# A change to a kernel

A Trainium2 kernel in raw Bass. Each change is traced through the code before it is run; then its result is given, and at the end why.

## The inputs

From the reference program:

~~~python
D_MODEL = 1024
BATCH = 1
SEQ = 256
DEPTH = 1
PLE_DIM = 256
N_DIFF_HEADS = 8
DIFF_HEAD_DIM = 64
DIFF_V_DIM = 2 * DIFF_HEAD_DIM
N_RET_HEADS = 4
RET_KEY_DIM = 128
RET_VAL_DIM = 2 * RET_KEY_DIM
D_FF = 4 * D_MODEL
Q_BLOCK = 128
RET_CHUNK = 128
EPS = 1e-6
DIFF_QK_W = N_DIFF_HEADS * 2 * DIFF_HEAD_DIM
DIFF_V_W = N_DIFF_HEADS * DIFF_V_DIM
RET_QK_W = N_RET_HEADS * RET_KEY_DIM
RET_V_W = N_RET_HEADS * RET_VAL_DIM
IN_SPLITS = (DIFF_QK_W, DIFF_QK_W, DIFF_V_W,
             RET_QK_W, RET_QK_W, RET_V_W, RET_V_W,
             D_MODEL, D_MODEL)
D_IN = sum(IN_SPLITS)
D_MIX = D_MODEL
MLA_HEADS = 8
MLA_NOPE = 64
MLA_ROPE = 32
MLA_V = 64
MLA_Q_RANK = 384
MLA_KV_RANK = 256
ROPE_BASE = 10000.0
MOBA_HEADS = 8
MOBA_HEAD_DIM = 64
MOBA_BLOCK = 256
MOBA_TOPK = 3
D_FF_2 = 2816
FFN_RES = 0.5
NEG_INF = -1e30
IN_SPLITS_2 = (MLA_Q_RANK, MLA_KV_RANK, MLA_ROPE,
             MOBA_HEADS * MOBA_HEAD_DIM, MOBA_HEADS * MOBA_HEAD_DIM, MOBA_HEADS * MOBA_HEAD_DIM)
def setup_inputs(seed=0):
    out = dict(first_inputs(seed))
    for name, value in second_inputs(seed + 1).items():
        if name != "x":
            out[name + "_2"] = value
    return out
def setup_inputs(seed=0):
    import zlib
    import numpy as np
    out = dict(_drawn_inputs(seed))
    spreads = {}
    factors = {'g_mix': 2.747,
     'lam_k1': 4.012,
     'lam_q2': 4.191,
     'g_diff_sub': 6.138,
     'g_ret_sub': 8.0,
     'g_mlp': 3.106,
     'g_ple': 200.0,
     'ffn1_norm_2': 6.52,
     'mix_norm_2': 6.453,
     'mla_q_norm_2': 8.0,
     'mla_kv_norm_2': 8.0,
     'ffn2_norm_2': 7.572,
     'final_norm_2': 20.45}
    for name, (base, spread) in spreads.items():
        noise = np.random.default_rng([zlib.crc32(name.encode()), seed]).standard_normal(out[name].shape)
        drawn = base * np.exp(spread * noise) if base else spread * noise
        out[name] = __import__('jax').numpy.asarray(drawn.astype(out[name].dtype))
    for name, factor in factors.items():
        out[name] = (out[name] * factor).astype(out[name].dtype)
    return out
~~~

## The kernel

This version passes the check below. Parts that the changes do not touch are left out, as marked.

~~~python
import math
from contextlib import ExitStack
import numpy as np
import concourse.bass as bass
from concourse import mybir
P = 128
D, TB, SEQ = 1024, 2, 256
KT = D // P
EPS = 1e-6
BIG = 1e30
RAW_SLOTS, HI_SLOTS = 6, 4
UNIT = 2048
HALF = 512
LINE = 2048
WARM = (7, 4)
DH, DHD = 8, 64
# ... lines 17 to 19 left out
IN_CB = 16
FF2 = 2816
SUB = 256
MH, NOPE, ROPE, MV = 8, 64, 32, 64
QR, KVR = 384, 256
BH, BD = 8, 64
MQ = NOPE + ROPE
UNITS = [("in", 32), ("bd", 4), ("br", 4), ("out", 4), ("ff", 32), ("pl", 1), ("pg", 4),
         ("f1", 33), ("in2", 10), ("uq", 2), ("ukv", 1), ("o2", 4), ("f2", 33)]
U0, _n = {}, 0
for _name, _count in UNITS:
    U0[_name] = _n
# ... lines 32 to 35 left out
O2_ROWS = (2, 3, 0, 1)
CB_IN2, CB_UQ, CB_UKV = IN_CB, IN_CB + len(IN2), IN_CB + len(IN2) + 2
ACC = {name: n for n, name in enumerate(["bd", "br", "out", "ff", "pg", "f1", "o2", "f2"])}
NORMS = ["mix", "mlp", "ple", "mid", "ffn1", "mix2", "ffn2", "final"]
NORM_X = {"mlp": "out", "ple": "ff", "mid": "pg", "mix2": "f1", "ffn2": "o2", "final": "f2"}
SQ = {item: n for n, item in enumerate(
# ... lines 42 to 48 left out
        return 4 * (KVR + ROPE)
    if U0["uq"] <= u < U0["ukv"]:
        return 3 * QR
    return UNIT
# ... lines 53 to 62 stand in the diff
            order += [("rv", k - 12)]
    order += [("ya", 0, 1)]
    order += [("ya", 1, h) for h in range(2)]
    order += [("yr", tb, h) for tb in range(TB) for h in range(2)]
    order += [("m", tb, h) for tb in range(TB) for h in range(2)]
    order += [("mlp", tb, h) for tb in range(TB) for h in range(2)]
    order += [("p",)]
    order += [("ff", i, tb) for i in range(DFF // HALF) for tb in range(TB)]
    order += [("ple", tb, h) for tb in range(TB) for h in range(2)]
    order += [("ffn1", tb, h) for tb in range(TB) for h in range(2)]
    order += [("f1", i, tb) for i in range(FF2 // SUB) for tb in range(TB)]
    order += [("mix2", tb, h) for tb in range(TB) for h in range(2)]
# ... lines 75 to 84 stand in the diff
def score_maps():
    order = [("d", 0, 0), ("d", 0, 1)]
    for k in range(6, IN_CB):
        if k - 5 < DH:
            order += [("d", k - 5, 0), ("d", k - 5, 1)]
        if 11 <= k < 15:
            order += [("r", k - 11)]
    order += [("b", h) for h in range(BH)] + [("l", h) for h in range(MH)]
    return {name: n for n, name in enumerate(order)}
WB, SM = work_batches(), score_maps()
SRC = {name: 4 * n for n, name in enumerate(["ya", "m", "final"])}
GAIN = {"c": 32, "final": 48}
X_SUM = {"mlp": "out", "ple": "ff", "ffn1": "pg", "mix2": "f1", "ffn2": "o2"}
X_HALF = {name: TB * n for n, name in enumerate(X_SUM)}
COLUMN = {"mix": 0, "mlp": 32, "ple": 40, "ffn1": 48, "mid": 56, "mix2": 64, "ffn2": 72, "yr": 80}
BLOCKS = 4
SOFT = {("d", h, c): 2 * h + c for h in range(DH) for c in range(2)}
SOFT.update({("b", h): 2 * DH + h for h in range(BH)})
SOFT.update({("l", h): 2 * DH + BH + h for h in range(MH)})
SPLIT, LOW, _n, _m = {}, {}, 0, 0
for _name in WB:
# ... lines 106 to 108 left out
    elif _name[0] in ("p", "ya", "m", "ff", "f1", "f2", "cq", "ckv", "cat"):
# ... lines 110 to 113 left out
def two_blocks(nc, x_d, p_d, g_mix, w_in, lam_q1, lam_k1, lam_q2, lam_k2, g_diff, g_ret, w_bd, w_br, w_out,
# ... lines 115 to 146 left out
    hA = [sb(f"hA_{s}", [P, KT, SEQ], f32r) for s in ("hi", "lo")]
    hB = [sb(f"hB_{s}", [P, KT, SEQ], f32r) for s in ("hi", "lo")]
    x = sb("x", [P, TB, D])
    src = sb("src", [P, TB, D])
# ... lines 151 to 167 left out
    qaT, kaT, va, qrT, krT, vr, gr, ga, yr, sT0, sT1 = lay(
# ... lines 169 to 172 left out
    qk_tm = lay(named["yr"], ("qk_tm0", [P, TB, HALF]), ("qk_tm1", [P, TB, HALF]))
# ... lines 174 to 184 left out
    (mq_tm, mk_tm, mv, mqT, mkT, cq, ckv, q_tm, k_tm, v_tm, qT, kT, pos_k, posdist, kr) = lay(
        arena, ("mq_tm", [P, TB, 512]), ("mk_tm", [P, TB, 512]), ("mv", [P, TB, 512]), ("mqT", [P, 4, SEQ]),
        ("mkT", [P, 4, SEQ]), ("cq", [P, TB, QR]), ("ckv", [P, TB, KVR + ROPE]),
        ("q_tm", [P, TB, MH, MQ]), ("k_tm", [P, TB, MH, MQ]), ("v_tm", [P, TB, MH, MV]),
        ("qT", [MQ, MH, SEQ]), ("kT", [MQ, MH, SEQ]), ("pos_k", [P, SEQ]), ("posdist", [P, 384]),
        ("kr", [P, TB, ROPE]))
# ... lines 191 to 198 left out
    bank = [ctx.enter_context(nc.psum_tensor(f"bank{i}", [P, HALF], f32)) for i in range(8)]
# ... lines 200 to 202 left out
    score = lambda name: bank[4 + SM[name] % 2]
# ... lines 204 to 215 left out
    unit_used = sem("unit_used")
# ... lines 217 to 231 left out
    proj_done, proj_out = sem("proj_done"), sem("proj_out")
    acc_done, acc_out = sem("acc_done"), sem("acc_out")
    up_done, act_ready, up_out = sem("up_done"), sem("act_ready"), sem("up_out")
    score_done, score_out = sem("score_done"), sem("score_out")
# ... lines 236 to 244 left out
    csq, c_src = sem("csq"), sem("c_src")
# ... lines 246 to 256 left out
    def _(sp):
        def load(u, pieces, turns=0):
            if u >= RAW_SLOTS:
                sp.wait_ge(unit_used, u - RAW_SLOTS + 1 + 12 * turns)
# ... lines 261 to 292 left out
        for cb in range(IN_CB):
# ... lines 294 to 330 left out
        for n, (c0, cols) in enumerate(IN2):
# ... lines 332 to 336 left out
        for n, j in enumerate(O2_ROWS):
            wide(U0["o2"] + n, w_out2, 2 * j * P)
        gated(U0["f2"], w_g2, w_u2, w_d2)
        for n in range(2 * TB):
            tb, cols = n // 2, slice(n % 2 * HALF, (n % 2 + 1) * HALF)
            sp.wait_ge(src_ready, SRC["final"] + n + 1)
            sp.dma_start(out_d[tb * P:(tb + 1) * P, cols], src[:, tb, cols]).then_inc(out_done, 16)
        sp.wait_ge(out_done, 16 * 2 * TB)
    def rows_of(name):
# ... lines 346 to 351 stand in the diff
            tb, k0, n, pair = name[2], 0 if kind == "ff" else 2 * (name[1] % 2), 4 if kind == "ff" else 2, fT
        elif kind == "cq":
            tb, k0, n, pair = name[1], 0, 3, cT
        else:
            tb, k0, n, pair = name[1], 4 * name[2], 4, hB if kind in ("ya", "m", "ple") else hA
        return ([t[:, k0:k0 + n, tb * P:(tb + 1) * P] for t in pair],
                b[:, 0:n * P].rearrange("p (k t) -> p k t", t=P))
    def rotate(engine, link, v, out, t, cos, sin):
        half = ROPE // 2
        link(engine.tensor_tensor(t[..., 0:half], v[..., half:ROPE], sin[..., 0:half], ALU.mult))
        link(engine.tensor_tensor(t[..., half:ROPE], v[..., 0:half], sin[..., half:ROPE], ALU.mult))
# ... lines 363 to 365 left out
    def _(pe):
        def product(outs, h, kt, tb, u, col):
            hi, lo = (t[:, kt, tb * P:(tb + 1) * P] for t in h)
            spans = [(o, slice(col + n * HALF, col + n * HALF + o.shape[-1])) for n, o in enumerate(outs)]
# ... lines 370 to 372 left out
        def products(outs, h, kt0, n, tb, u, cols, first, last, du=0, t0=0, operand=None):
            if u > 1:
                pe.wait_ge(lo_ready, u + 1 + du)
            for t in range(t0, n):
# ... lines 377 to 385 left out
                for m, (o, a, w) in enumerate(todo):
                    mm = pe.matmul(o, a, w, start=first and t == 0 and m < len(outs),
                                   stop=last and t == n - 1 and m >= len(todo) - len(outs))
            return mm
# ... lines 390 to 392 left out
        def turn(name, blocks, dw=0):
            work_free(WB[name], dw)
            col = 0
            for blk in blocks:
                rows, cols = blk.shape[0], blk.shape[-1]
                mm = pe.transpose(work(name)[0:cols, col:col + rows], blk, ident)
                col += rows
            mm.then_inc(work_done, 1)
        def turned(name, dw=0):
            n = WB[name]
            pe.wait_ge(work_out[n % 2], n // 2 + 1 + dw)
        def block_ready(name, n):
            if n < BLOCKS - 1:
                pe.wait_ge(norm_lo, LOW[name] + n + 1)
            else:
                turned(name)
        def turn_rows(name, buf, tb, halves=range(2)):
            for h in halves:
# ... lines 411 to 416 left out
                turn((name, tb, h), [buf[:, tb, (4 * h + j) * P:(4 * h + j + 1) * P] for j in range(4)])
        def src_turn(name, tb):
            turn_rows(name, x if name in X_SUM else src, tb)
        def narrow_block(out, name, u, tb, cols, middle=None):
            for j in range(2):
                mm = products([out], hA, 4 * j, 4, tb, u + j, cols, j == 0, j == 1, operand=name)
                if tb:
                    mm.then_inc(unit_used, 1)
                if middle and j == 0:
                    middle()
            return mm
        def scores(name, q, k, h):
            m, b = SM[name], score(name)
            if m >= 2:
# ... lines 431 to 440 stand in the diff
            pe.matmul(b[:, 0:cols], a[:, 0:P], v[0], start=True, stop=True)
            pe.matmul(b[:, cols:2 * cols], a[:, P:2 * P], v[0], start=True, stop=False)
            pe.matmul(b[:, cols:2 * cols], a[:, 2 * P:384], v[1], start=False, stop=True).then_inc(work_done, 1)
        def diff_turn(h):
            pe.wait_ge(comb_ready, h + 1)
            w = L[:, SOFT["d", h, 1] % 4, :]
            turn(("a", h), [w[:, j * P:(j + 1) * P] for j in range(3)])
        def diff_out(h):
            pe.wait_ge(proj_out, 12)
            turned(("a", h))
            apply_weights(("v", h), aT[h % 2], [va[:, tb, h * P:(h + 1) * P] for tb in range(TB)], P)
        def ret_scores(h):
            if h == 0:
                turned(("qk", 6, 1))
                turned(("qk", 7, 1))
            pe.wait_ge(score_out, SM["r", h] - 1)
            b = score(("r", h))
            pe.matmul(b[:, 0:SEQ], krT[:, h, 0:P], qrT[:, h, :], start=True, stop=True)
            pe.matmul(b[:, SEQ:384], krT[:, h, P:SEQ], qrT[:, h, P:SEQ], start=True, stop=True)\
              .then_inc(score_done, 1)
        def ret_out(h):
            pe.wait_ge(score_out, SM["r", h] + 1)
            pe.wait_ge(proj_out, 20)
            apply_weights(("rv", h), sT[h % 2], [vr[:, tb, h * RV:(h + 1) * RV] for tb in range(TB)], RV)
        def mix_turn(tb, half):
            pe.wait_ge(x_in[2 * tb + half], 16)
# ... lines 467 to 472 stand in the diff
        pe.wait_ge(zeros_ready, 1)
        warm_up(WARM[0])
        pe.wait_ge(ident_in, 16)
        for cb in range(IN_CB):
            u = U0["in"] + 2 * cb
            if cb >= 2:
                pe.wait_ge(proj_out, 2 * cb - 2)
            if cb == 0:
# ... lines 481 to 485 left out
                products(sums[0], hA, 0, 2, 0, 0, HALF, True, False, operand="mix")
                mix_turn(1, 0)
                products(sums[0], hA, 0, 4, 0, 0, HALF, False, False, t0=2, operand="mix")
                mix_turn(0, 1)
                products(sums[1], hA, 0, 4, 1, 0, HALF, True, False, operand="mix").then_inc(unit_used, 1)
                products(sums[0], hA, 4, 2, 0, 1, HALF, False, False, operand="mix")
                mix_turn(1, 1)
                products(sums[0], hA, 4, 4, 0, 1, HALF, False, True, t0=2, operand="mix").then_inc(proj_done, 1)
                products(sums[1], hA, 4, 4, 1, 1, HALF, False, True, operand="mix").then_inc(unit_used, 1)
            else:
                for j in range(2):
                    for tb in range(TB):
                        mm = products([proj(cb, tb)[:, :]], hA, 4 * j, 4, tb, u + j, HALF, j == 0, j == 1)
# ... lines 499 to 509 stand in the diff
                pe.wait_ge(g_in[2], 48)
                gain_turn(2)
            if cb == 5:
                pe.wait_ge(g_ready, 2)
                turned(("qk", 3, 0))
                turned(("qk", 3, 1))
                diff_scores(0)
            if 6 <= cb < 14:
# ... lines 518 to 531 stand in the diff
                pe.wait_ge(acc_out, n - 1 + tb)
        def unit(h, u0, j, tb, operand):
            return products([acc(tb, c)[:, :] for c in range(2)], h, 2 * j, 2, tb, u0 + j, D, j == 0, j == 3,
                            operand=operand if operand in COLUMN else None)
        def square_product(name, h, u0, operand, before=None, steps=()):
            steps = dict(steps)
            for tb in range(TB):
                acc_free(name, tb)
                for j in range(4):
                    if j % 2 == 0 and operand not in COLUMN:
                        turned((operand, tb, j // 2))
                    if j == 0 and before:
                        before(tb)
                    mm = unit(h, u0, j, tb, operand)
                    if tb:
                        mm.then_inc(unit_used, 1)
                    elif j == 3:
                        mm.then_inc(acc_done, 1)
# ... lines 550 to 554 left out
        pe.wait_ge(proj_out, 2 * IN_CB)
        square_product("bd", hB, U0["bd"], "ya",
                       steps={(0, 1): lambda: src_turn("ya", 1), (1, 1): lambda: yr_turn(0)})
        square_product("br", hA, U0["br"], "yr", steps={(0, 1): lambda: yr_turn(1), (1, 2): lambda: src_turn("m", 0)})
# ... lines 559 to 563 left out
        def ff_turn(name, i, done, cols, di=0, blocks=range(TB)):
            for tb in blocks:
                pe.wait_ge(up_out, done - 1 + tb + 2 * di)
                turn((name, i, tb), [act_f[:, tb, j * P:(j + 1) * P] for j in range(cols // P)], di)
        def ff_up(u, name, i, steps, cols, du=0, di=0):
            for j in range(2):
                for tb in range(TB):
                    if j == 0:
                        pe.wait_ge(up_out, 2 * steps - 1 + tb + 2 * di)
                    mm = products([up(tb)[:, :]], hA, 4 * j, 4, tb, u + j, HALF, j == 0, j == 1, du)
                    if j and tb == 0:
                        mm.then_inc(up_done, 1)
                mm.then_inc(unit_used, 1)
# ... lines 577 to 581 left out
        turn(("p",), [p_sb[:, tb, k * P:(k + 1) * P] for k in range(2) for tb in range(TB)])
        def relu_step(i, r=0, start=False):
            v = U0["ff"] + 2 + 4 * (i - 1)
            ff_up(v, "ff", i, i, HALF, 12 * r, 3 * r)
            for j in range(2):
                for tb in range(TB):
                    if j == 0:
                        turned(("ff", i - 1, tb), 3 * r)
                    if start and j == 0:
                        acc_free("ff", tb)
                    mm = products([acc(tb, c)[:, :] for c in range(2)], fT, 2 * j, 2, tb, v + 2 + j, D,
                                  start and j == 0, False, 12 * r)
                mm.then_inc(unit_used, 1)
# ... lines 595 to 600 left out
        def ple_product(tb):
            if tb:
                pe.wait_ge(pl_out, 1)
            turned(("p",))
            mm = products([bank[4 + c][:, :] for c in range(2)], pT, 0, 2, tb, U0["pl"], D, True, True)
            mm.then_inc(unit_used if tb else pl_done, 1)
        ple_product(0)
        for tb in range(TB):
            turned(("ff", last, tb))
            for j in range(2):
                mm = products([acc(tb, c)[:, :] for c in range(2)], fT, 2 * j, 2, tb, u + 30 + j, D, False, j == 1)
                if tb:
                    mm.then_inc(unit_used, 1)
            if tb == 0:
                mm.then_inc(acc_done, 1)
# ... lines 616 to 620 left out
        def gated(name, norm, base):
            u, n = U0[name], FF2 // SUB
            ff_up0(u, norm)
            def down(v, i, tb, r=0, first=False, last=False):
                turned((name, i, tb), 4 * r)
                return products([acc(tb, c)[:, :] for c in range(2)], fT, 2 * (i % 2), 2, tb, v, D, first, last,
                                12 * r)
            def step(i, r=0):
                v = u + 2 + 3 * (i - 1)
                ff_up(v, name, i, base + i, SUB, 12 * r, 4 * r)
                for tb in range(TB):
                    if i == 1:
                        acc_free(name, tb)
                    mm = down(v + 2, i - 1, tb, r, i == 1)
                mm.then_inc(unit_used, 1)
# ... lines 636 to 645 left out
            ff_turn(name, i, 2 * (base + n), SUB, blocks=(1,))
            down(v + 3, i, 0, last=True).then_inc(acc_done, 1)
            down(v + 2, i - 1, 1).then_inc(unit_used, 1)
            if name == "f1":
# ... lines 650 to 668 stand in the diff
            b = work(name)
            work_free(WB[name])
            for h in (2 * j, 2 * j + 1):
                turned((kind + "a", h))
                v = [mv[:, tb, h * BD:(h + 1) * BD] if kind == "b" else v_tm[:, tb, h, :] for tb in range(TB)]
                a, c = aT[h % 2], h % 2 * 2 * BD
                pe.matmul(b[:, c:c + BD], a[:, 0:P], v[0], start=True, stop=True)
# ... lines 676 to 681 stand in the diff
                pe.wait_ge(proj_out, 2 * cb - 2)
            if n == 0:
                pe.wait_ge(acc_out, 2 * ACC["f1"] + 1)
                narrow_block(proj(cb, 0)[:, :], "mix2", u, 0, cols, lambda: src_turn("mix2", 1))\
# ... lines 686 to 688 left out
            else:
                for j in range(2):
                    for tb in range(TB):
# ... lines 692 to 708 stand in the diff
            for tb in range(TB):
                turned(("cq", tb))
                mm = products([proj(cb, tb)[:, 0:QR]], cT, 0, 3, tb, U0["uq"] + n, QR, True, True)
                mm.then_inc(unit_used if tb else proj_done, 1)
        def keys_values(tb):
            pe.wait_ge(proj_out, 2 * CB_UKV)
            turned(("ckv",))
            mm = products([acc(tb, c)[:, :] for c in range(2)], [t[:, 3:5, :] for t in cT], 0, 2, tb, U0["ukv"], D,
                          True, True)
            mm.then_inc(unit_used if tb else proj_done, 1)
        def turn_heads(buf):
            for j in range(MH // 2):
                for n, (h, tb) in enumerate((h, tb) for h in (2 * j, 2 * j + 1) for tb in range(TB)):
                    mm = pe.transpose(bank[j][0:MQ, n * P:(n + 1) * P], buf[:, tb, h, :], ident)
                mm.then_inc(heads_done, 1)
        def turn_queries():
            pe.wait_ge(rot_ready, 1)
            pe.wait_ge(proj_out, 2 * CB_UKV + 2)
            turn_heads(q_tm)
        def turn_keys():
            pe.wait_ge(k_full, 1)
            for copied in heads_out:
                pe.wait_ge(copied, MH // 4)
            turn_heads(k_tm)
# ... lines 733 to 773 stand in the diff
    @block.scalar
    def _(act):
        def loads(u):
            return 32 * (u // RAW_SLOTS + (u % RAW_SLOTS > 1))
        def hi(u, turns=0):
            if u >= N_UNITS:
                return
            if u >= HI_SLOTS:
                act.wait_ge(unit_used, u - HI_SLOTS + 1 + 12 * turns)
# ... lines 783 to 785 left out
        def split(name, di=0):
            act.wait_ge(work_done, WB[name] + 1 + 2 * di)
            (dst, _), b = rows_of(name)
            if name[0] not in COLUMN:
                act.activation(dst, b, ACT.Copy).then_inc(split_hi, 1)
                return
            c0 = COLUMN[name[0]] + BLOCKS * name[2]
            act.wait_ge(g_ready, 1 if name[0] == "mix" else 2)
            for n in range(BLOCKS):
                act.activation(dst[:, n, :], b[:, n, :], ACT.Copy, scale=g_col[:, c0 + n:c0 + n + 1]).then_inc(split_hi, 1)
        def split_rows(name, tb):
            for h in range(2):
                split((name, tb, h))
        def squares(name, tb):
            n = SQ[name, tb]
            if name == "mix":
                for half in range(2):
                    act.wait_ge(x_in[2 * tb + half], 16)
# ... lines 804 to 814 left out
        def proj_ready(cb, tb, last_unit):
            if tb == 0:
                act.wait_ge(proj_done, cb + 1)
            else:
                act.wait_ge(unit_used, last_unit + 1)
        def proj_copy(cb):
            dst = [(qk_tm[cb % 2], 0)] * 4 + [(va, 0), (va, HALF)] + [(qk_tm[cb % 2], 0)] * 2
            dst += [(b, c) for b in (vr, gr, ga, gg) for c in (0, HALF)]
            buf, c0 = dst[cb]
            for tb in range(TB):
                proj_ready(cb, tb, U0["in"] + 2 * cb + 1)
                f = ACT.Sigmoid if cb > 12 else ACT.Copy
                act.activation(buf[:, tb, c0:c0 + HALF], proj(cb, tb)[:, :], f, scale=inv_rms("mix", tb))\
                   .then_inc(proj_out, 1)
        def exps(m, ready):
            act.wait_ge(score_out, ready + 1)
            for tb, c in enumerate((slice(0, P), slice(P, 384))):
                e = act.activation(L[:, m % 4, c], L[:, m % 4, c], ACT.Exp, bias=mn[:, m, tb:tb + 1], scale=-1.0,
                                   accum_out=sm[:, m, tb:tb + 1])
            e.then_inc(exp_ready, 1)
# ... lines 835 to 873 left out
        for k in range(IN_CB + 1):
# ... lines 875 to 877 left out
            if k == 14:
                act.wait_ge(proj_out, 26)
# ... lines 880 to 921 left out
        def step_ready(i, tb, last_unit, di=0, du=0):
            if tb == 0:
                act.wait_ge(up_done, i + 1 + di)
            else:
                act.wait_ge(unit_used, last_unit + 1 + du)
        def relu(i, tb, r=0):
# ... lines 928 to 948 left out
        for tb in range(TB):
            split(("ff", 7, tb))
        def ple_copy(tb):
            if tb == 0:
                act.wait_ge(pl_done, 1)
            else:
                act.wait_ge(unit_used, U0["pl"] + 1)
# ... lines 956 to 958 left out
        def ple_gate(tb):
            if tb == 0:
                act.wait_ge(acc_done, ACC["pg"] + 1)
            else:
                act.wait_ge(unit_used, U0["pg"] + 4)
# ... lines 964 to 989 left out
        def gated(name, norm, base):
# ... lines 991 to 998 left out
            def step(i, r=0):
                v = u + 2 + 3 * (i - 1)
                hi(v + 3, r)
                for tb in range(TB):
                    split((name, i - 1, tb), 4 * r)
# ... lines 1004 to 1012 left out
            for tb in range(TB):
                split((name, i - 1, tb))
            hi(v + 3)
            silu(i, 0)
            split((name, i, 0))
            hi(v + 4)
            silu(i, 1)
            split((name, i, 1))
            hi(v + 5)
        gated("f1", "ffn1", DFF // HALF)
        def in2_copy(n):
            buf, cols = [(cq, QR), (ckv, KVR + ROPE), (mq_tm, 512), (mk_tm, 512), (mv, 512)][n]
            for tb in range(TB):
                proj_ready(CB_IN2 + n, tb, U0["in2"] + 2 * n + 1)
                act.activation(buf[:, tb, :], proj(CB_IN2 + n, tb)[:, 0:cols], ACT.Copy, scale=inv_rms("mix2", tb))\
                   .then_inc(proj_out, 1)
        def pair(kind, j, last):
            weights_copy(kind + "a", 2 * j)
            if not last:
                for h in (2 * j + 2, 2 * j + 3):
                    exps(SOFT[kind, h], SM[kind, h])
# ... lines 1034 to 1039 left out
        for n in range(1, 5):
# ... lines 1041 to 1046 left out
            if n == 2:
                act.wait_ge(proj_out, 2 * (CB_IN2 + 2))
                for tb in range(TB):
                    for m, (buf, cols) in enumerate(((cq, QR), (ckv, KVR))):
                        if tb or m:
                            act.wait_ge(csq, 2 * tb + m)
# ... lines 1053 to 1063 stand in the diff
        def queries_copy(n):
            for tb in range(TB):
                proj_ready(CB_UQ + n, tb, U0["uq"] + n)
                act.activation(q_tm[:, tb, 4 * n:4 * n + 4, :],
                               proj(CB_UQ + n, tb)[:, 0:QR].rearrange("p (h c) -> p h c", c=MQ), ACT.Copy,
                               scale=rsc[:, tb:tb + 1]).then_inc(proj_out, 1)
        def keys_values_copy(tb):
# ... lines 1071 to 1075 left out
                kv = act.activation(v_tm[:, tb, 4 * c:4 * c + 4, :], heads[:, :, NOPE:NOPE + MV], ACT.Copy, scale=scale)
            kv.then_inc(proj_out, 1)
        def heads_copy(first, buf):
            for j in (1, 3):
# ... lines 1080 to 1089 stand in the diff
        keys_values_copy(0)
        pair("b", 1, False)
        keys_values_copy(1)
        act.wait_ge(kr_ready, 1)
        for tb in range(TB):
            k = act.activation(k_tm[:, tb, :, NOPE:MQ], kr[:, tb, :].unsqueeze(1).to_broadcast([P, MH, ROPE]), ACT.Copy)
        k.then_inc(k_full, 1)
        pair("b", 2, False)
# ... lines 1098 to 1115 stand in the diff
        hi(U0["f2"] + 2)
        squares("ffn2", 1)
        split_rows("ffn2", 1)
        hi(U0["f2"] + 3)
        gated("f2", "ffn2", DFF // HALF + FF2 // SUB)
        for tb in range(TB):
            squares("final", tb)
    @block.vector
    def _(vec):
# ... lines 1125 to 1129 left out
        def lo(u, du=0):
            if u >= N_UNITS:
                return
            vec.wait_ge(hi_ready, u + 1 + du)
            w = unit_width(u)
            vec.tensor_tensor(w_lo[u % RAW_SLOTS][:, 0:w], raw[u % RAW_SLOTS][:, 0:w],
                              w_hi[u % HI_SLOTS][:, 0:w].bitcast(f32), ALU.subtract).then_inc(lo_ready, 1)
        def split(name, di=0):
            (hi, dst), b = rows_of(name)
            if name[0] not in COLUMN:
                vec.wait_ge(split_hi, SPLIT[name] + 1 + 2 * di)
                vec.tensor_tensor(dst, b, hi.bitcast(f32), ALU.subtract).then_inc(work_out[WB[name] % 2], 1)
                return
            c0 = COLUMN[name[0]] + BLOCKS * name[2]
            vec.wait_ge(split_hi, SPLIT[name] + BLOCKS)
            for n in range(BLOCKS):
                vec.scalar_tensor_tensor(out=dst[:, n, :], in0=b[:, n, :], scalar=g_col[:, c0 + n:c0 + n + 1],
                                         in1=hi[:, n, :].bitcast(f32), op0=ALU.mult, op1=ALU.subtract)\
                   .then_inc(norm_lo if n < BLOCKS - 1 else work_out[WB[name] % 2], 1)
        def split_rows(name, tb):
            for h in range(2):
                split((name, tb, h))
        def sums_ready(name, tb):
            if tb == 0:
                vec.wait_ge(acc_done, ACC[name] + 1)
            else:
                vec.wait_ge(unit_used, U0[name] + dict(UNITS)[name])
# ... lines 1157 to 1162 left out
        def logits(name, b, scale):
            m = SOFT[name]
            vec.wait_ge(score_done, SM[name] + 1)
            for tb, c in enumerate((slice(0, P), slice(P, 384))):
                t = vec.tensor_tensor_reduce(out=L[:, m % 4, c], in0=score(name)[:, c], in1=b[:, c], scale=-scale,
                                             scalar=3e38, op0=ALU.add, op1=ALU.min, accum_out=mn[:, m, tb:tb + 1])
            t.then_inc(score_out, 1)
        def diff_logits(h):
            vec.wait_ge(bias_ready, h + 1)
            for c in range(2):
                logits(("d", h, c), bias[h % 2], DHD ** -0.5)
# ... lines 1174 to 1220 left out
        for k in range(IN_CB):
# ... lines 1222 to 1243 left out
            if 11 <= step < 15:
                h = step - 11
                vec.wait_ge(decay_in[h % 2], 16 * (h // 2 + 1))
                vec.wait_ge(score_done, SM["r", h] + 1)
                vec.tensor_tensor(sT[h % 2][:, :], score(("r", h))[:, 0:384], decay[h % 2][:, :], ALU.mult)\
                   .then_inc(score_out, 1)
# ... lines 1250 to 1279 left out
        for tb in range(TB):
# ... lines 1281 to 1290 left out
        vec.wait_ge(proj_out, 2 * IN_CB)
# ... lines 1292 to 1323 left out
        def square(i, tb, r=0):
# ... lines 1325 to 1345 left out
        for tb in range(TB):
# ... lines 1347 to 1465 left out
        def block_logits(kind, h):
            if kind == "b":
                vec.wait_ge(bias_ready, DH + h + 1)
                logits(("b", h), bias[h % 2], BD ** -0.5)
            else:
                logits(("l", h), mask, MQ ** -0.5)
        def next_pair(kind, j):
            for h in (2 * j, 2 * j + 1):
                block_logits(kind, h)
        def pair_y(kind, j):
            m, n = SOFT[kind, 2 * j], WB[kind + "v", j]
# ... lines 1477 to 1479 left out
            c0 = (2 * j + (MH if kind == "b" else 0)) * BD
            vec.tensor_tensor(src[:, :, c0:c0 + 2 * BD].rearrange("p t (h c) -> p h t c", c=BD),
                              work((kind + "v", j))[:, 0:4 * BD].rearrange("p (h t c) -> p h t c", h=2, t=TB),
                              rsm[:, m:m + 2, :].unsqueeze(3).to_broadcast([P, 2, TB, BD]), ALU.mult)\
               .then_inc(work_out[n % 2], 1)
        def pair(kind, j, last):
            n = WB[kind + "a", 2 * j + 1]
            vec.wait_ge(work_done, n + 1)
            vec.tensor_copy(aT[1][:, :], work((kind + "a", 2 * j + 1))[:, 0:384]).then_inc(work_out[n % 2], 1)
            if not last:
                next_pair(kind, j + 1)
        def heads_copy(first, buf):
            for j in (0, 2):
                vec.wait_ge(heads_done, first + j + 1)
                vec.tensor_copy(buf[:, 2 * j:2 * j + 2, :], bank[j][0:MQ, :].rearrange("p (h t) -> p h t", t=SEQ))\
# ... lines 1495 to 1508 left out
        for tb in range(TB):
            for n, (buf, c0, cols) in enumerate(((cq, 0, QR), (ckv, QR, KVR))):
                vec.tensor_tensor(buf[:, tb, 0:cols], buf[:, tb, 0:cols], gain[:, c0:c0 + cols], ALU.mult)\
                   .then_inc(c_src, 1)
        lo(U0["in2"] + 6)
        rotate(vec, link, ckv[:, :, KVR:KVR + ROPE], kr[:, :, :], rope_t[:, :, :], cos2[:, :, :], sin2[:, :, :])\
            .then_inc(kr_ready, 1)
        lo(U0["in2"] + 7)
# ... lines 1517 to 1526 stand in the diff
        lo(U0["uq"] + 1)
        next_pair("b", 0)
        lo(U0["ukv"])
        pair("b", 0, False)
        pair_y("b", 0)
        pair("b", 1, False)
        pair_y("b", 1)
        pair("b", 2, False)
        heads_copy(0, qT)
# ... lines 1536 to 1554 stand in the diff
        split_rows("ffn2", 0)
        x_add("o2", 1, 1.0)
        split_rows("ffn2", 1)
        lo(U0["f2"] + 2)
# ... lines 1559 to 1561 left out
    def _(pool):
# ... lines 1563 to 1585 left out
        def gain_rows(n, *rows):
            for k, g in enumerate(rows):
                pool.dma_start(g_rows[n][8 * k:8 * k + 8, :], g.rearrange("(k p) -> k p", p=P)).then_inc(g_in[n], 16)
        pool.wait_ge(unit_used, 1)
# ... lines 1590 to 1593 left out
        for n, lam in enumerate((lam_q1, lam_k1, lam_q2, lam_k2)):
# ... lines 1595 to 1600 left out
        for h in range(DH):
            if h >= 2:
                pool.wait_ge(score_out, SM["d", h - 2, 1] + 1)
            head_bias(h, negdist, alibi(h), DHD ** -0.5)
        for h in (2, 3):
            pool.wait_ge(score_out, SM["r", h - 2] + 1)
# ... lines 1607 to 1620 left out
        for tb in range(TB):
# ... lines 1622 to 1625 left out
        for tb in range(TB):
# ... lines 1627 to 1636 left out
        def block_bias(h):
            if h >= 2:
                pool.wait_ge(score_out, SM["b", h - 2] + 1)
# ... lines 1640 to 1648 left out
        pool.wait_ge(proj_out, 2 * CB_UKV)
# ... lines 1650 to 1655 left out
        pool.wait_ge(c_src, 4)
# ... lines 1657 to 1665 left out
def _constants():
# ... lines 1667 to 1677 left out
    half = ROPE // 2
# ... lines 1679 to 1698 left out
~~~

## The check

Each version is built for the chip and then run in the instruction-level simulator with its race detector on. The run must end, and the outputs must be finite and agree with the reference within bounds. A version can fail by a data race, a semaphore race, a deadlock, NaN or inf, wrong values, a read of memory that it has not written, or a refusal by the build. The simulator fills memory that was never written with NaN and refuses most reads of bytes that still belong to an earlier tile.

## Change 1, to the kernel above

~~~diff
--- before.py
+++ after.py
@@ -53,10 +53,10 @@
 def work_batches():
     order = [("mix", 0, 0), ("mix", 1, 0), ("mix", 0, 1), ("mix", 1, 1)]
     for k in range(IN_CB):
-        if k in (1, 2, 3, 4, 7, 8):
+        if k in (1, 2, 3, 4):
             order += [("qk", k - 1, tb) for tb in range(TB)]
         if 6 <= k < 14:
-            order += [("a", k - 6), ("v", k - 6)]
+            order += [("a", k - 6), ("qk", k - 1, 0), ("v", k - 6), ("qk", k - 1, 1)] if k in (7, 8) else [("a", k - 6), ("v", k - 6)]
         if k == IN_CB - 1:
             order += [("ya", 0, 0)]
         if 12 <= k:
@@ -75,10 +75,14 @@
     order += [("mq", tb) for tb in range(TB)] + [("cq", 0), ("cq", 1), ("ckv",)] + [("mk", tb) for tb in range(TB)]
     for j in range(BH // 2):
         order += [("ba", 2 * j), ("ba", 2 * j + 1), ("bv", j)]
-    order += [("cat", tb, 1) for tb in range(TB)]
+        if j == 2:
+            order += [("cat", 2)]
+    order += [("cat", 3)]
     for j in range(MH // 2):
         order += [("la", 2 * j), ("la", 2 * j + 1), ("lv", j)]
-    order += [("cat", tb, 0) for tb in range(TB)]
+        if j == 2:
+            order += [("cat", 0)]
+    order += [("cat", 1)]
     order += [("ffn2", tb, h) for tb in range(TB) for h in range(2)]
     order += [("f2", i, tb) for i in range(FF2 // SUB) for tb in range(TB)]
     return {name: n for n, name in enumerate(order)}
@@ -346,6 +350,8 @@
         kind, b = name[0], work(name)
         if kind == "p":
             return [t[:, :, :] for t in pT], b[:, :].rearrange("p (k t) -> p k t", t=SEQ)
+        if kind == "cat":
+            return [t[:, 2 * name[1]:2 * name[1] + 2, :] for t in hA], b[:, :].rearrange("p (k t) -> p k t", t=SEQ)
         if kind == "ckv":
             return [t[:, 3:5, :] for t in cT], b[:, :].rearrange("p (k t) -> p k t", t=SEQ)
         if kind in ("ff", "f1", "f2"):
@@ -431,10 +437,16 @@
                 pe.wait_ge(score_out, m - 1)
             pe.matmul(b[:, 0:P], q[:, h, 0:P], k[:, h, 0:P], start=True, stop=True)
             pe.matmul(b[:, P:384], q[:, h, P:SEQ], k[:, h, :], start=True, stop=True).then_inc(score_done, 1)
+        def half_scores(names, q, k, h):
+            halves = [(score(name), slice(c * DHD, (c + 1) * DHD)) for c, name in enumerate(names)]
+            if SM[names[0]] >= 2:
+                pe.wait_ge(score_out, SM[names[1]] - 1)
+            for b, half in halves:
+                pe.matmul(b[:, 0:P], q[half, h, 0:P], k[half, h, 0:P], start=True, stop=True)
+            for b, half in halves:
+                pe.matmul(b[:, P:384], q[half, h, P:SEQ], k[half, h, :], start=True, stop=True).then_inc(score_done, 1)
         def diff_scores(h):
-            for c in range(2):
-                half = slice(c * DHD, (c + 1) * DHD)
-                scores(("d", h, c), qaT[half], kaT[half], h)
+            half_scores([("d", h, c) for c in range(2)], qaT, kaT, h)
         def apply_weights(name, a, v, cols):
             b = work(name)
             work_free(WB[name])
@@ -467,6 +479,8 @@
             turn(("mix", tb, half), [x[:, tb, (4 * half + j) * P:(4 * half + j + 1) * P] for j in range(4)])
         def gain_turn(n):
             pe.transpose(bank[4][:, 32 * n:32 * n + 32], g_rows[n][0:32, :], ident[0:32, 0:32]).then_inc(g_turned, 1)
+        def qk_turn(cb, tb):
+            turn(("qk", cb - 1, tb), [qk_tm[(cb - 1) % 2][:, tb, j * P:(j + 1) * P] for j in range(4)])
         def warm_up(n):
             for _ in range(n):
                 pe.matmul(bank[5][:, :], junk[:, 0:P], junk[:, 0:HALF], start=True, stop=True)
@@ -499,11 +513,10 @@
                         if j and tb == 0:
                             mm.then_inc(proj_done, 1)
                     mm.then_inc(unit_used, 1)
-            if cb in (1, 2, 3, 4, 7, 8):
+            if cb in (1, 2, 3, 4):
                 pe.wait_ge(proj_out, 2 * cb)
                 for tb in range(TB):
-                    turn(("qk", cb - 1, tb),
-                         [qk_tm[(cb - 1) % 2][:, tb, j * P:(j + 1) * P] for j in range(4)])
+                    qk_turn(cb, tb)
             if cb == 2:
                 pe.wait_ge(g_in[1], 64)
                 gain_turn(1)
@@ -518,14 +531,21 @@
                 diff_turn(cb - 6)
                 if cb < 13:
                     diff_scores(cb - 5)
+                else:
+                    ret_scores(cb - 11)
+                if cb in (7, 8):
+                    pe.wait_ge(proj_out, 2 * cb)
+                    qk_turn(cb, 0)
                 diff_out(cb - 6)
+                if cb in (7, 8):
+                    qk_turn(cb, 1)
             if cb == IN_CB - 1:
                 turn_rows("ya", src, 0, (0,))
             if cb >= 12:
                 ret_out(cb - 12)
             if cb == IN_CB - 1:
                 turn_rows("ya", src, 0, (1,))
-            if 11 <= cb < 15:
+            if 11 <= cb < 15 and cb != 13:
                 ret_scores(cb - 11)
         def acc_free(name, tb):
             if n := 2 * ACC[name]:
@@ -650,19 +670,19 @@
                 src_turn("mix2", 0)
             down(v + 3, i, 1, last=True).then_inc(unit_used, 1)
         gated("f1", "ffn1", DFF // HALF)
-        def head_scores(kind, h):
+        def pair_scores(kind, j):
             if kind == "b":
-                half = slice(h % 2 * BD, h % 2 * BD + BD)
-                scores(("b", h), mqT[half], mkT[half], h // 2)
+                half_scores([("b", 2 * j), ("b", 2 * j + 1)], mqT, mkT, j)
             else:
-                scores(("l", h), qT, kT, h)
+                for h in (2 * j, 2 * j + 1):
+                    scores(("l", h), qT, kT, h)
         def pair(kind, j, beside):
             for h in (2 * j, 2 * j + 1):
                 m = SOFT[kind, h]
                 pe.wait_ge(exp_ready, m + 1)
                 turn((kind + "a", h), [L[:, m % 4, b * P:(b + 1) * P] for b in range(3)])
-                if 2 * j + 2 < BH:
-                    head_scores(kind, h + 2)
+            if 2 * j + 2 < BH:
+                pair_scores(kind, j + 1)
             if beside:
                 beside()
             name = (kind + "v", j)
@@ -676,6 +696,21 @@
                 pe.matmul(b[:, c + BD:c + 2 * BD], a[:, P:2 * P], v[0], start=True, stop=False)
                 mm = pe.matmul(b[:, c + BD:c + 2 * BD], a[:, 2 * P:384], v[1], start=False, stop=True)
             mm.then_inc(work_done, 1)
+        def heads_turn(name, buf, cb):
+            pe.wait_ge(proj_out, 2 * cb + 2)
+            for tb in range(TB):
+                turn((name, tb), [buf[:, tb, b * P:(b + 1) * P] for b in range(4)])
+        def mq_turn():
+            heads_turn("mq", mq_tm, CB_IN2 + 2)
+        def cq_turn():
+            pe.wait_ge(c_src, 4)
+            for tb in range(TB):
+                turn(("cq", tb), [cq[:, tb, k * P:(k + 1) * P] for k in range(3)])
+        def ckv_turn():
+            turn(("ckv",), [ckv[:, tb, k * P:(k + 1) * P] for k in range(2) for tb in range(TB)])
+        def mk_turn():
+            heads_turn("mk", mk_tm, CB_IN2 + 3)
+        between = {(0, 0): cq_turn, (0, 1): ckv_turn, (1, 0): mk_turn, (1, 1): lambda: None}
         for n, (_, cols) in enumerate(IN2):
             cb, u = CB_IN2 + n, U0["in2"] + 2 * n
             if n >= 2:
@@ -692,17 +727,12 @@
                         mm = products([proj(cb, tb)[:, 0:cols]], hA, 4 * j, 4, tb, u + j, cols, j == 0, j == 1)
                         if j and tb == 0:
                             mm.then_inc(proj_done, 1)
-                    mm.then_inc(unit_used, 1)
-            if n in (3, 4):
-                name, buf = (("mq", mq_tm), ("mk", mk_tm))[n - 3]
-                pe.wait_ge(proj_out, 2 * cb)
-                for tb in range(TB):
-                    turn((name, tb), [buf[:, tb, b * P:(b + 1) * P] for b in range(4)])
+                        if tb:
+                            mm.then_inc(unit_used, 1)
+                        if n == 4:
+                            between[j, tb]()
             if n == 3:
-                pe.wait_ge(c_src, 4)
-                for tb in range(TB):
-                    turn(("cq", tb), [cq[:, tb, k * P:(k + 1) * P] for k in range(3)])
-                turn(("ckv",), [ckv[:, tb, k * P:(k + 1) * P] for k in range(2) for tb in range(TB)])
+                mq_turn()
         def queries(n):
             cb = CB_UQ + n
             pe.wait_ge(proj_out, 2 * cb - 2)
@@ -733,41 +763,39 @@
         def output(n, tb, t0=0, t1=2):
             if n == 0:
                 pe.wait_ge(proj_out, 2 * CB_UKV + 1 + tb)
-            if n % 2 == 0:
-                turned(("cat", tb, 1 - n // 2))
+            turned(("cat", O2_ROWS[n]))
             return products([acc(tb, c)[:, :] for c in range(2)], hA, 2 * O2_ROWS[n], t1, tb, U0["o2"] + n, D,
                             n == 0, n == 3, t0=t0)
         def output_step(n, tb):
             mm = output(n, tb)
             if tb:
                 mm.then_inc(unit_used, 1)
-        queries(0)
         for tb in range(TB):
             turned(("mk", tb))
-        for h in range(2):
-            head_scores("b", h)
+        pair_scores("b", 0)
+        queries(0)
         queries(1)
         pe.wait_ge(proj_out, 2 * (CB_IN2 + 5))
+        def cat_turn(n):
+            turned((("l" if n < 2 else "b") + "v", 2 * (n % 2) + 1))
+            turn(("cat", n), [src[:, tb, (2 * n + k) * P:(2 * n + k + 1) * P] for k in range(2) for tb in range(TB)])
         for j, beside in enumerate((lambda: keys_values(0), lambda: keys_values(1), turn_queries, turn_keys)):
             pair("b", j, beside)
+            if j == 2:
+                cat_turn(2)
         for copied in heads_out:
             pe.wait_ge(copied, MH // 2)
-        for h in range(2):
-            head_scores("l", h)
-        turned(("bv", BH // 2 - 1))
-        for tb in range(TB):
-            turn(("cat", tb, 1), [src[:, tb, (4 + k) * P:(5 + k) * P] for k in range(4)])
+        pair_scores("l", 0)
         output_step(0, 0)
-        for j, beside in enumerate((lambda: output_step(0, 1), lambda: output_step(1, 0), lambda: output(1, 1, t1=1),
-                                    None)):
+        cat_turn(3)
+        for j, beside in enumerate((lambda: output_step(0, 1), lambda: output_step(1, 0), lambda: output_step(1, 1),
+                                    lambda: output(2, 0))):
             pair("l", j, beside)
-        turned(("lv", MH // 2 - 1))
-        for tb in range(TB):
-            turn(("cat", tb, 0), [src[:, tb, k * P:(k + 1) * P] for k in range(4)])
-        output(1, 1, t0=1).then_inc(unit_used, 1)
-        output(2, 0)
+            if j == 2:
+                cat_turn(0)
+        cat_turn(1)
+        output(2, 1).then_inc(unit_used, 1)
         output(3, 0).then_inc(acc_done, 1)
-        output(2, 1).then_inc(unit_used, 1)
         src_turn("ffn2", 0)
         output(3, 1).then_inc(unit_used, 1)
         gated("f2", "ffn2", DFF // HALF + FF2 // SUB)
@@ -1053,11 +1081,10 @@
                         k = 2 * m + tb
                         act.activation(junk[:, 0:cols], buf[:, tb, 0:cols], ACT.Square, accum_out=ssc[:, k:k + 1])\
                            .then_inc(csq, 1)
-            if n == 4:
-                split(("cq", 0))
-                split(("cq", 1))
-                split(("ckv",))
             hi(U0["in2"] + 3 + 2 * n)
+        split(("cq", 0))
+        split(("cq", 1))
+        split(("ckv",))
         in2_copy(4)
         hi(U0["ukv"])
         act.wait_ge(cstd, 1)
@@ -1080,10 +1107,10 @@
                 act.wait_ge(heads_done, first + j + 1)
                 act.activation(buf[:, 2 * j:2 * j + 2, :], bank[j][0:MQ, :].rearrange("p (h t) -> p h t", t=SEQ),
                                ACT.Copy).then_inc(heads_out[1], 1)
+        for h in range(2):
+            exps(SOFT["b", h], SM["b", h])
         queries_copy(0)
         hi(U0["o2"])
-        for h in range(2):
-            exps(SOFT["b", h], SM["b", h])
         queries_copy(1)
         hi(U0["o2"] + 1)
         pair("b", 0, False)
@@ -1098,18 +1125,18 @@
         heads_copy(0, qT)
         hi(U0["o2"] + 2)
         pair("b", 3, True)
+        split(("cat", 2))
         heads_copy(MH // 2, kT)
         hi(U0["o2"] + 3)
-        for tb in range(TB):
-            split(("cat", tb, 1))
         for h in range(2):
             exps(SOFT["l", h], SM["l", h])
+        split(("cat", 3))
         for j in range(MH // 2):
             pair("l", j, j == MH // 2 - 1)
             if j == 1:
                 hi(U0["f2"])
-        for tb in range(TB):
-            split(("cat", tb, 0))
+        split(("cat", 0))
+        split(("cat", 1))
         hi(U0["f2"] + 1)
         squares("ffn2", 0)
         split_rows("ffn2", 0)
@@ -1517,10 +1544,10 @@
         lo(U0["in2"] + 8)
         for tb in range(TB):
             turned_copy(("mq", tb), mqT[:, :, tb * P:(tb + 1) * P])
+        lo(U0["in2"] + 9)
         split(("cq", 0))
         split(("cq", 1))
         split(("ckv",))
-        lo(U0["in2"] + 9)
         lo(U0["uq"])
         for tb in range(TB):
             turned_copy(("mk", tb), mkT[:, :, tb * P:(tb + 1) * P])
@@ -1536,19 +1563,20 @@
         pair_y("b", 2)
         lo(U0["o2"])
         pair("b", 3, True)
+        split(("cat", 2))
         heads_copy(MH // 2, kT)
         pair_y("b", 3)
         next_pair("l", 0)
-        for tb in range(TB):
-            split(("cat", tb, 1))
         lo(U0["o2"] + 1)
+        split(("cat", 3))
         for j in range(MH // 2):
             pair("l", j, j == MH // 2 - 1)
+            if j == 3:
+                split(("cat", 0))
             pair_y("l", j)
             if j < 2:
                 lo(U0["o2"] + 2 + j)
-        for tb in range(TB):
-            split(("cat", tb, 0))
+        split(("cat", 1))
         lo(U0["f2"])
         lo(U0["f2"] + 1)
         x_add("o2", 0, 1.0)
~~~

### Trace

1. The hunks in order.
 - `work_batches`: at k=7,8 the order becomes a, qk(k-1,0), v, qk(k-1,1). `("cat", n)` for n = 2, 3, 0, 1 replaces `("cat", tb, half)`, with cat 2 after bv 2 and cat 0 after lv 2.
 - `rows_of`: cat maps to `hA[:, 2n:2n+2, :]`.
 - `half_scores`: two 64-row score products are interleaved over score banks 4 and 5.
 - PE, input loop: `qk_turn` moves around `diff_out`, and `ret_scores(2)` moves ahead of `diff_out(7)`.
 - PE, second block: `pair_scores`; the mq turns after n=3 and the cq/ckv/mk turns placed inside n=4 of IN2; `cat_turn`; a new order of the `output` products.
 - ACT: cq/ckv splits after the loop, `exps` before `queries_copy(0)`, cat splits in new places.
 - DVE: `lo(U0["in2"] + 9)` before the cq splits, cat splits in new places.

2. `half_scores`: do the two names share a bank? `score_maps` gives d0 = 0,1; d1 = 2,3; up to d6 = 12,13; r0 = 14; d7 = 15,16; r1 = 17; r2 = 18; r3 = 19; b = 20..27; l = 28..35. Every pair has two parities, so the row tiles at partitions 0-63 and 64-127 write different banks. The wait is `score_out >= SM[names[1]] - 1`. For b2,b3 = 22,23 that is 22, so readers of 20 and 21 are done. Each matmul has `start=True, stop=True`, so no partial sum can be lost. Matmuls complete in program order by the Trainium skill's page on TensorE, so the increments of `score_done` come in SM order. Closed.

3. `ret_scores(2)` at cb=13 waits for `score_out >= 17`, that is all of 0..16. `diff_turn(7)` has already waited for `comb_ready` 8, which needs the d7 logits. DVE then writes `sT[0]` after `score_done` 19. The earlier reader of `sT[0]` is `ret_out(0)`, issued at cb=12, ahead of that matmul on PE. Closed.

4. qk turns. Batch numbers: mix 0..3, qk0..3 = 4..11, a0=12, v0=13, a1=14, qk6,0=15, v1=16, qk6,1=17, a2=18, qk7,0=19, v2=20, qk7,1=21. PE issues `diff_turn(1)`, `diff_scores(2)`, qk 15, v 16, qk 17, in agreement with the numbers. Is the DVE order compatible? The copies of qk6 lie in the left-out lines 1222 to 1243, so whether they stand before the work that raises `comb_ready` cannot be settled. This stays open.

5. `rows_of` for cat: `cat_turn` lays blocks for k, then tb, at columns (2k+tb)*128, which matches "p (k t)" with t=256. cat 2 reads src columns 512..767. `pair_y("b", 0)` and `pair_y("b", 1)` write c0 = 512 and 640, 128 wide, and `turned(("bv", 1))` covers both. cat 3 waits for bv 3, cat 0 for lv 1, cat 1 for lv 3. `output(n)` waits for cat `O2_ROWS[n]` and reads `hA` from 2*`O2_ROWS[n]`. Data and indices are right.

6. IN2, n=4. PE issues j=0 tb=0, cq turns, tb=1, ckv turn, j=1 tb=0, mk turns, tb=1. Work order mq, cq, ckv, mk holds. DVE does `lo(U0["in2"] + 9)` before the cq splits, so the j=1 product has its low half while ACT does the three splits before `in2_copy(4)`. `mk_turn` waits for `proj_out` 2*(CB_IN2+3)+2, raised by ACT's copies of n=3 inside its loop. No cycle is visible.

7. `exps` for b0,b1 now precede `queries_copy(0)`. PE has `pair_scores("b", 0)` before `queries(0)`. DVE reaches `next_pair("b", 0)` after `lo(U0["uq"] + 1)`, and ACT's `hi(U0["ukv"])` is issued before the exps. No cycle is visible.

8. Order of the split semaphore: WB gives cat 2, 3, 0, 1; ACT and DVE both split 2, 3, 0, 1. `SPLIT` counts agree, provided cat still counts one each.

9. Work banks around cat 2. Let ba4 = x. Then ba5 = x+1, bv2 = x+2, cat2 = x+3, ba6 = x+4, ba7 = x+5, bv3 = x+6, cat3 = x+7. PE issues `pair("b", 2)`, `cat_turn(2)`, then in `pair("b", 3)` the turns of ba6 and ba7. `turn` starts with `work_free(WB[name], dw)`. The body of `work_free` is left out, but release goes through `work_out[WB[name] % 2]`, and `turned` waits for `work_out[n % 2]` at n//2+1, so parity p has one buffer reused every two numbers. ba7 = x+5 therefore needs batch x+3 released, and x+3 is now cat 2.

10. Who releases cat 2? Only DVE's `split(("cat", 2))`, with `.then_inc(work_out[WB[name] % 2], 1)`. Its place is after `pair("b", 3, True)`. That call begins with `n = WB[kind + "a", 2 * j + 1]` and `vec.wait_ge(work_done, n + 1)`, so for j=3 it waits for `work_done` x+6, the increment of the ba7 turn itself.

11. The cycle: PE holds the ba7 turn until cat 2 is released. DVE holds the release of cat 2 behind the wait for ba7. Can ACT break it? ACT copies ba6 (x+4, whose bank needs only bv2, released by `pair_y("b", 2)`), then runs `split(("cat", 2))`, which raises `split_hi` only and not `work_out`. `work_done` stays at x+5 and DVE needs x+6. The queues are in program order on DVE, so the later split cannot overtake.

12. Was the old order free of it? There ba7 followed ba6, bv2 and ba5, so the batch two before ba7 was bv2, released by `pair_y("b", 2)` ahead of `pair("b", 3, True)`. The inserted number shifted the predecessor of ba7 from bv2 to cat 2. If `work_free` waited for less, ba7 would overwrite cat 2 before DVE reads it, so some guard must be there for the old code to be ordered.

13. The l side repeats the shape: lv2 = y+2, cat0 = y+3, la7 = y+5. DVE runs `pair("l", 3, ...)`, which waits for la7, and only then `if j == 3: split(("cat", 0))`. The same cycle would hold there. cat 3 is different: la0 needs bv3, la1 needs cat 3, and DVE's `split(("cat", 3))` stands before `pair("l", 0)`, which waits for la1. That one is sound.

14. Weighing: indices, score banks and split counts close. The open point on qk copies could only give a hang too. The cycle ba7 turn → release of cat 2 → DVE wait for ba7 does not depend on timing and is met in every schedule that gets that far. The forecast is that the kernel stops in `pair("b", 3)`. The one unprinted link is `work_free`, whose content is fixed by the two-way `work_out` counting.

Verdict before the run: it deadlocks (chance of passing: 6 in 100).

### Result

The version deadlocked.

~~~text
DeadlockException: Deadlock detected!
simulate(): machine quiescent with 26 timeline(s) still parked — deadlock:
  core 0 I-4642: parked on SemWait { wait: SyncWait { sync_type: semaphore, id: 149, ant_name: Some("work_out1"), wait_mode: sem_ge_imm, wait_value: Some(60), wait_reg: None }, receive_overhead_ns: 29 }
  core 0 I-6730: parked on SemWait { wait: SyncWait { sync_type: semaphore, id: 182, ant_name: Some("heads_done"), wait_mode: sem_ge_imm, wait_value: Some(6), wait_reg: None }, receive_overhead_ns: 8 }
  core 0 I-763: parked on SemWait { wait: SyncWait { sync_type: semaphore, id: 119, ant_name: Some("unit_used"), wait_mode: sem_ge_imm, wait_value: Some(128), wait_reg: None }, receive_overhead_ns: 0 }
  core 0 I-8027: parked on SemWait { wait: SyncWait { sync_type: semaphore, id: 147, ant_name: Some("work_done"), wait_mode: sem_ge_imm, wait_value: Some(122), wait_reg: None }, receive_overhead_ns: 7 }
[cut]
~~~

## Trying a fix

Steps 9 to 11 found it. `("ba", 7)` is batch 121: the park on `work_out1` at 60 is its turn wanting cat 2, batch 119, released; `work_done` at 122 is DVE's wait in `pair("b", 3, True)`. `heads_done` at 6 is ACT behind them. Step 13 names the same cycle at cat 0.

~~~diff
--- before.py
+++ after.py
@@ -1563,6 +1563,6 @@
         pair_y("b", 2)
         lo(U0["o2"])
+        split(("cat", 2))
         pair("b", 3, True)
-        split(("cat", 2))
         heads_copy(MH // 2, kT)
         pair_y("b", 3)
@@ -1571,7 +1571,7 @@
         split(("cat", 3))
         for j in range(MH // 2):
-            pair("l", j, j == MH // 2 - 1)
             if j == 3:
                 split(("cat", 0))
+            pair("l", j, j == MH // 2 - 1)
             pair_y("l", j)
             if j < 2:
~~~

DVE now releases 119 before waiting for 121, and 133 before 135. Each split needs ACT's `split_hi`, raised after copying batch 120 or 134; those turns need only 118 or 132, released by the preceding `pair_y`. So no new cycle appears, and the split order 2, 3, 0, 1 is unchanged. The remaining risk is a race or a second stall in the output and `ffn2` part, which the stopped run never reached. Chance of passing: 88 in 100.

The patched version passed the check.

The pass confirms, in the simulator and not on a chip, that both moves together remove the stop; the move at `("cat", 0)` was not tested alone. The patch cures the fault and keeps every part of the change. It gives up one freedom: VectorE now waits for ScalarE's `split_hi`, which follows the copy of `("ba", 6)` or `("la", 6)`, before its own `pair`. That turns 120 and 134 need only 118 and 132 is likely, as `work_free` is left out.

## Why change 1 failed

The deciding rule follows from the two alternating work slots: a batch must be released before the releasing engine's own queue waits for the batch two later. It comes, likely, from the left-out `work_free`, with which `turn` starts; `turned`, which waits for `work_out[n % 2]` at n // 2 + 1, shows how the releases are counted.

Before the change, `("bv", 2)` stood two places ahead of `("ba", 7)`, and `pair_y("b", 2)` released it in time. A chip would hang too: the Trainium skill's "Debugging Trainium Hangs" names unsatisfiable semaphore waits as a cause.

The trace in hindsight. Steps 9 to 11 decided it and hold. Step 11's claim that ScalarE gets through its split is borne out by the `heads_done` wait of 6, which stands in the later `heads_copy(MH // 2, kT)`.

Step 14 overreaches: that the qk copies "could only give a hang too" has no printed line behind it. Steps 4 and 14 touch left-out lines there; the repair leaves those lines alone and passes, which settles the doubt for the simulator only. Steps 9, 11 and 12 rest on an inferred `work_free`; the value 60 supports them. Step 13's second cycle, at `("la", 7)`, was never reached by a run; the patched version moves VectorE's `split(("cat", 0))` and does not have it.

To carry over. When a batch is inserted into a numbered order over two alternating slots, recount which batch each later one must wait for, and check that the releasing engine frees that predecessor before its own queue waits for the later batch.
